# Two-layer conditioned transformer backbone with attention, gMLP and gated convolutional feed-forward

A Trainium2 kernel in Tile, and a series of changes to it. Each change is traced through the code, then its result is given.

The kernel keeps 384 tokens feature-major in eight tiles `x[k]` and runs attention, a feed-forward network, a gMLP mixer and a second feed-forward network over them. Large products use `mac`, which takes each operand as a high and a low float32r part and issues three matmuls. Weights stream through rotating slots (`st` 3, `hi` 5, `lo` 5, `adw` 4), and the eight PSUM banks are divided over `ps_mm` (3), `ps_sc` (2), `ps_ta`, `ps_tb` and `ps_ad` (1 each). The scope `written` keeps the PE, Activation, DVE and SP instructions of most of the attention stage in the order of the code, while Tile inserts the waits for data and slots. In the opening part, `turn_x` transposes the token-major `xs` into the `acc` banks, `copy_x` moves them to `x`, and `shaped` builds the normalised input of the V products.

## The inputs

The reference program's inputs, by name, type and shape:

~~~text
x_prompt: float32 [1, 128, 1024]
x_sample: float32 [1, 256, 1024]
cache_k: float32 [1, 1, 16, 128, 64]
cache_v: float32 [1, 1, 16, 128, 64]
c: float32 [1, 1024]
c_ctx: float32 [1024]
w_ada: float32 [2, 1024, 6144]
b_ada: float32 [2, 6144]
norm_mix_g: float32 [2, 1024]
norm_ffn_g: float32 [2, 1024]
norm_final_g: float32 [1024]
w_qkv: float32 [1, 1024, 3072]
w_attn_out: float32 [1, 1024, 1024]
rpb: float32 [1, 16, 15, 31]
w_gmlp_in: float32 [1, 1024, 4096]
g_gmlp_v: float32 [1, 2048]
w_spatial: float32 [1, 16, 128, 128]
b_spatial: float32 [1, 16, 128]
w_gmlp_out: float32 [1, 2048, 1024]
w_ffn_up: float32 [2, 1024, 5632]
w_ffn_conv: float32 [2, 3, 5632]
b_ffn_conv: float32 [2, 5632]
w_ffn_down: float32 [2, 2816, 1024]
~~~

## The kernel

This version passes the check below.

~~~python
from contextlib import ExitStack
import concourse.bass as bass
import concourse.tile as tile
from concourse import mybir
from concourse.masks import make_identity
from concourse._compat import with_exitstack
F32 = mybir.dt.float32
F32R = mybir.dt.float32r
BF16 = mybir.dt.bfloat16
AF = mybir.ActivationFunctionType
ALU = mybir.AluOpType
AX = mybir.AxisListType
P = 128
D = 1024
KD = D // P
NPR = 128
NSA = 256
NT = NPR + NSA
GROUPS = ((0, 0, NPR), (1, NPR, NT))
HD = 64
NPAIR = 8
E2 = 2048
NG = 16
FF = 2816
KF = FF // P
EPS = 1e-6
FAR = 1e30
SM, CM, GM, SF, CF, GF = range(6)
O_MIXG, O_FFNG, O_FIN, O_GV, O_CW, O_CB = 0, 16, 32, 40, 56, 320
NPRM = 408
ADA_BUFS = 4
@with_exitstack
def backbone(ctx: ExitStack, tc: tile.TileContext, x_in, cond_in, condr_in, b_ada_in, prm_in,
             ckT_in, cv_in, wsT_in, bs_in, rpb_in, w_ada, w_ada0, w_adaT, w_qk, w_v, w_o, w_gu, w_gv,
             w_gout, w_up, w_down, y_out, skT_out, sv_out):
    nc = tc.nc
    PSUM = bass.MemoryType.PSUM
    cst = ctx.enter_context(tc.tile_pool(name="cst", bufs=1))
    stg = ctx.enter_context(tc.tile_pool(name="stg", bufs=3))
    whp = ctx.enter_context(tc.tile_pool(name="whp", bufs=5))
    wlp = ctx.enter_context(tc.tile_pool(name="wlp", bufs=5))
    adp = ctx.enter_context(tc.tile_pool(name="adp", bufs=ADA_BUFS))
    hp = ctx.enter_context(tc.tile_pool(name="hp", bufs=1))
    tmp = ctx.enter_context(tc.tile_pool(name="tmp", bufs=1))
    ps_mm = ctx.enter_context(tc.tile_pool(name="ps_mm", bufs=3, space=PSUM))
    ps_sc = ctx.enter_context(tc.tile_pool(name="ps_sc", bufs=2, space=PSUM))
    ps_ta = ctx.enter_context(tc.tile_pool(name="ps_ta", bufs=1, space=PSUM))
    ps_tb = ctx.enter_context(tc.tile_pool(name="ps_tb", bufs=1, space=PSUM))
    ps_ad = ctx.enter_context(tc.tile_pool(name="ps_ad", bufs=1, space=PSUM))
    def bank(pool):
        return pool.tile([P, 512], F32, name="bank", tag="bank")
    written = tc.manual_schedule(engines={mybir.EngineType.PE, mybir.EngineType.Activation,
                                          mybir.EngineType.DVE, mybir.EngineType.SP})
    written.__enter__()
    xs = [wlp.tile([P, D], F32R, name="lo", tag="lo").bitcast(F32) for _ in range(3)]
    for b in range(3):
        (nc.sync, nc.scalar)[b % 2].dma_start(xs[b], x_in[b])
    x = [cst.tile([P, NT], F32, name=f"x{k}") for k in range(KD)]
    cond = cst.tile([P, KD, 2], F32, name="cond")
    nc.gpsimd.dma_start(cond, cond_in)
    b_ada = cst.tile([P, 2, 48], F32, name="b_ada")
    nc.gpsimd.dma_start(b_ada, b_ada_in)
    prm = cst.tile([P, NPRM], F32, name="prm")
    nc.gpsimd.dma_start(prm, prm_in)
    zero = cst.tile([P, 1], F32, name="zero")
    nc.vector.memset(zero, 0.0)
    nc.scalar.activation(zero, zero, AF.Silu)
    fill = cst.tile([P, 512], BF16, name="fill")
    nc.vector.memset(fill, 1.0)
    cond_s = cst.tile([P, KD, 32], F32, name="cond_s")
    nc.vector.memset(cond_s, 0.0)
    ident = cst.tile([P, P], F32, name="ident")
    make_identity(nc, ident)
    ones = cst.tile([P, P], F32, name="ones")
    nc.vector.memset(ones, 1.0)
    mhalf = cst.tile([P, 4], F32, name="mhalf")
    nc.vector.memset(mhalf, -0.5)
    def col(o):
        return prm[:, o:o + 1]
    def load(src, ahead=0):
        a, b = src.shape[1], src.shape[2]
        n = a * b
        st = stg.tile([P, 1024], F32, name="st", tag="st")
        hi = whp.tile([P, 1024], F32R, name="hi", tag="hi")
        nc.sync.dma_start(st[:, :n].rearrange("p (a b) -> p a b", b=b), src)
        lo = wlp.tile([P, 1024], F32R, name="lo", tag="lo")
        with tc.high_priority(ahead):
            nc.scalar.copy(hi[:, :n], st[:, :n])
            nc.vector.tensor_tensor(lo[:, :n], st[:, :n], hi[:, :n].bitcast(F32), ALU.subtract)
        return (hi[:, :n].rearrange("p (a b) -> p a b", b=b),
                lo[:, :n].rearrange("p (a b) -> p a b", b=b))
    def mac(out, a, b, start, stop):
        nc.tensor.matmul(out, a[0], b[0], start=start, stop=False)
        nc.tensor.matmul(out, a[0], b[1], start=False, stop=False)
        nc.tensor.matmul(out, a[1], b[0], start=False, stop=stop)
    def split(hi, lo, src):
        nc.scalar.copy(hi, src)
        nc.vector.tensor_tensor(lo, src, hi.bitcast(F32), ALU.subtract)
    mods = [cst.tile([P, 6, KD, 2], F32, name=f"mod{l}") for l in range(2)]
    def gain(l, pc, ks):
        g = (O_MIXG if pc == CM else O_FFNG) + 8 * l
        n = ks.stop - ks.start
        nc.vector.scalar_tensor_tensor(
            mods[l][:, pc, ks], mods[l][:, pc, ks], 1.0,
            prm[:, g + ks.start:g + ks.stop].unsqueeze(2).to_broadcast([P, n, 2]),
            ALU.add, ALU.mult)
    def ada_load(f, late=False):
        w = []
        for hf in range(2):
            st = adp.tile([P, D], F32, name="adw", tag="adw")
            if late:
                nc.vector.memset(st[:, 0:1], 0.0)
            w.append(st.rearrange("p (a b) -> p a b", b=256))
            nc.sync.dma_start(w[hf], w_ada0[f, hf])
        return w
    def ada_products(w):
        pa = bank(ps_ad)
        for kk in range(4):
            for hf in range(2):
                for q in range(2):
                    j = 2 * hf + q
                    nc.tensor.matmul(pa[32 * j:32 * j + 32, 0:P], cond_s[:, 4 * hf + kk, :],
                                     w[hf][:, kk, P * q:P * q + P], start=(kk == 0),
                                     stop=(kk == 3), tile_position=(0, 32 * j))
        sb = tmp.tile([P, 256], F32, name="ada_sb", tag="ada_sb")
        nc.scalar.copy(sb[:, :P], pa[:, :P])
        return sb
    def ada_turned(f, sb, tp):
        nc.tensor.transpose(tp[:, :P], sb[:, :P], ident)
        t = tp[:, :P].rearrange("p (h q r) -> p h q r", h=2, r=32)
        m = mods[0][:, 0:2, f]
        nc.vector.tensor_tensor(m, t[:, 0, :, 0:2],
                                b_ada[:, 0, 0:16].rearrange("p (q k) -> p q k", q=2)[:, :, f]
                                .unsqueeze(2).to_broadcast([P, 2, 2]), ALU.add)
        nc.vector.tensor_tensor(m, m, t[:, 1, :, 0:2], ALU.add)
        gain(0, CM, slice(f, f + 1))
    class Ada:
        def __init__(self):
            order = [(0, GM), (0, SF), (0, CF)]
            self.todo = [(l, pc, k) for l, pc in order for k in range(KD)]
            self.ready = []
            self.pa = self.done = None
        def load(self, n):
            for _ in range(n):
                if len(self.ready) == ADA_BUFS or not self.todo:
                    return
                l, pc, k = self.todo.pop(0)
                t = adp.tile([P, D], F32, name="adw", tag="adw")
                nc.sync.dma_start(t, w_ada[k * P:(k + 1) * P, (pc - GM) * D:(pc - GM + 1) * D])
                self.ready.append((l, pc, k, t))
        def run(self, n):
            for _ in range(n):
                if not self.ready:
                    self.load(1)
                self.one(*self.ready.pop(0))
        def one(self, l, pc, k, t):
            self.flush()
            if k == 0:
                self.pa = bank(ps_ad)
            for j in range(4):
                nc.tensor.matmul(self.pa[32 * j:32 * j + 32, 0:256], cond_s[:, k, :],
                                 t[:, 256 * j:256 * j + 256], start=(k == 0),
                                 stop=(k == KD - 1), tile_position=(0, 32 * j))
            if k == KD - 1:
                sb = tmp.tile([P, 256], F32, name="ada_sb", tag="ada_sb")
                nc.scalar.copy(sb, self.pa[:, 0:256])
                self.done = (l, pc, sb)
        def flush(self):
            if self.done is None:
                return
            l, pc, sb = self.done
            self.done = None
            tp = bank(ps_tb)
            for b in range(2):
                nc.tensor.transpose(tp[:, b * P:(b + 1) * P], sb[:, b * P:(b + 1) * P], ident)
            m = mods[l][:, pc]
            nc.vector.tensor_tensor(
                m.rearrange("p (j b) c -> p j b c", b=2),
                tp[:, 0:256].rearrange("p (b j r) -> p j b r", b=2, r=32)[:, :, :, 0:2],
                b_ada[:, l, pc * 8:pc * 8 + 8].rearrange("p (j b) -> p j b", b=2)
                .unsqueeze(3).to_broadcast([P, 4, 2, 2]), ALU.add)
            if pc == CF:
                gain(l, pc, slice(0, KD))
    ada = Ada()
    class AdaV:
        def __init__(self):
            self.cs = self.junk = None
            def both(l, p, q):
                return [(l, pc, k) for k in range(KD) for pc in (p, q)]
            def one(l, p):
                return [(l, p, k) for k in range(KD)]
            self.todo = (both(1, SM, CM)[:8]
                         + [t for k in range(KD) for t in ((0, GF, k), both(1, SM, CM)[8 + k])]
                         + one(1, GM) + both(1, SF, CF) + one(1, GF))
        def start(self, pool):
            self.cs = [pool.tile([P, D], F32, name=f"cs{c}") for c in range(2)]
            self.junk = pool.tile([P, D], BF16, name="junk")
            for c in range(2):
                nc.sync.dma_start(self.cs[c], condr_in[c:c + 1, :].partition_broadcast(P))
                nc.scalar.activation(self.cs[c], self.cs[c], AF.Silu)
        def run(self, n):
            for _ in range(n):
                l, pc, k = self.todo.pop(0)
                t = adp.tile([P, D], F32, name="adw", tag="adw")
                nc.sync.dma_start(t, w_adaT[l, pc, k])
                m = mods[l][:, pc, k]
                for c in range(2):
                    tc.keep_in_program_order(nc.vector.tensor_tensor_reduce(
                        self.junk, t, self.cs[c], 1.0, 0.0, ALU.mult, ALU.add, m[:, c:c + 1]))
                nc.vector.tensor_scalar(m, m, b_ada[:, l, pc * 8 + k:pc * 8 + k + 1], None, ALU.add)
                if pc in (CM, CF):
                    gain(l, pc, slice(k, k + 1))
    ada_v = AdaV()
    def mod(l, pc, k, c):
        return mods[l][:, pc, k, c:c + 1]
    sq = {}
    def square(k, tag="t384", apart=True):
        sq["last"] = None
        if k == 0:
            sq["acc"] = tmp.tile([P, NT], F32, name="sqacc", tag="sqacc")
            nc.scalar.activation(sq["acc"], x[k], AF.Square)
            return
        t = tmp.tile([P, NT], F32, name="t384", tag=tag, bufs=2 if tag == "t384" else 1)
        nc.scalar.activation(t, x[k], AF.Square)
        if k < KD - 1 or not apart:
            nc.vector.tensor_tensor(sq["acc"], sq["acc"], t, ALU.add)
        else:
            sq["last"] = t
    def sums(pin=False, between=None):
        ss = bank(ps_tb)
        srcs = [src for src in (sq["acc"], sq["last"]) if src is not None]
        for i, src in enumerate(srcs):
            if i and between is not None:
                between()
            for b in range(3):
                mm = nc.tensor.matmul(ss[:, 2 * b:2 * b + 2], src[:, b * P:(b + 1) * P], ones[:, 0:2],
                                 start=(i == 0 and b == 0), stop=(i == len(srcs) - 1 and b == 2))
                if pin:
                    tc.keep_in_program_order(mm)
        return ss
    def inverse(ss):
        v = tmp.tile([P, 4], F32, name="rv", tag="rv", bufs=2)
        return rsqrt(ss[:, 0:6].rearrange("p (b c) -> p b c", c=2)[:, :, 0], v[:, 0:3], 1.0 / D)
    def rms():
        return spread(inverse(sums()))
    def spread(r):
        R = bank(ps_tb)
        for b in range(3):
            mm = nc.tensor.matmul(R[:, b * P:(b + 1) * P], r[:, b:b + 1].to_broadcast([P, P]), ident,
                                  start=True, stop=True)
        return R
    def rsqrt(src, v, scale):
        n = v.shape[1]
        nc.vector.tensor_scalar(v, src, scale, EPS, ALU.mult, ALU.add)
        y = tmp.tile([P, 4], F32, name="ry", tag="ry", bufs=2)[:, :n]
        nc.gpsimd.tensor_tensor(y, v, mhalf[:, :n], ALU.pow)
        t = tmp.tile([P, 4], F32, name="rt", tag="rt", bufs=2)[:, :n]
        nc.vector.tensor_tensor(t, y, y, ALU.mult)
        nc.vector.scalar_tensor_tensor(t, t, -0.5, v, ALU.mult, ALU.mult)
        r = tmp.tile([P, 4], F32, name="rr", tag="rr", bufs=2)[:, :n]
        nc.vector.scalar_tensor_tensor(r, t, 1.5, y, ALU.add, ALU.mult)
        return r
    hhi = hp.tile([P, KD, NT + 2], F32R, name="hhi")
    hlo = hp.tile([P, KD, NT + 2], F32R, name="hlo")
    def modulated(l, shift, scale, k, R):
        u = tmp.tile([P, NT], F32, name="t384", tag="t384", bufs=2)
        for c, a, b in GROUPS:
            nc.vector.scalar_tensor_tensor(u[:, a:b], x[k][:, a:b], mod(l, scale, k, c),
                                           R[:, a:b], ALU.mult, ALU.mult)
            nc.scalar.activation(hhi[:, k, a:b], u[:, a:b], AF.Identity,
                                 bias=mod(l, shift, k, c))
            nc.vector.scalar_tensor_tensor(hlo[:, k, a:b], u[:, a:b], mod(l, shift, k, c),
                                           hhi[:, k, a:b].bitcast(F32),
                                           ALU.add, ALU.subtract)
    def early(nxt, k):
        l, shift, scale = nxt
        split(hhi[:, k, NT:], hlo[:, k, NT:], mods[l][:, shift, k])
        for c, a, b in GROUPS:
            g = mod(l, scale, k, c)
            nc.scalar.activation(hhi[:, k, a:b], x[k][:, a:b], AF.Copy, scale=g)
            nc.vector.scalar_tensor_tensor(hlo[:, k, a:b], x[k][:, a:b], g,
                                           hhi[:, k, a:b].bitcast(F32), ALU.mult, ALU.subtract)
    def norm_first(nxt, units):
        w = [load(u) for u in units]
        Rp = rms()
        R = tmp.tile([P, NT], F32, name="R0", tag="R0")
        nc.scalar.copy(R, Rp[:, :NT])
        ps = [bank(q) for q in (ps_mm, ps_mm, ps_sc, ps_ta)[:len(w)]]
        for k in range(KD):
            for wi, p in zip(w, ps):
                mac(p[:, :NT + 2], wsel(wi, k, slice(0, P)), h(k, slice(0, NT + 2)),
                    k == 0, k == KD - 1)
        for k in range(KD):
            modulated(*nxt, k, R)
        return ps, R
    def late(ps, R, wkp):
        t = wkp.tile([P, NT], F32, name="lt", tag="lt")
        c = wkp.tile([P, 2], F32, name="lc", tag="lc")
        nc.vector.tensor_tensor(t, ps[:, :NT], R, ALU.mult)
        nc.vector.tensor_copy(c, ps[:, NT:NT + 2])
        return t, c
    def h(k, s=slice(0, NT)):
        return hhi[:, k, s], hlo[:, k, s]
    def residual(l, gate, m, ps, nxt=None):
        for c, a, b in GROUPS:
            nc.vector.scalar_tensor_tensor(x[m][:, a:b], ps[:, a:b], mod(l, gate, m, c),
                                           x[m][:, a:b], ALU.mult, ALU.add)
        square(m, apart=nxt is None)
        if nxt is not None:
            early(nxt, m)
        if l == 1 and gate == GF:
            nc.scalar.activation(x[m], x[m], AF.Copy, scale=col(O_FIN + m))
    def wsel(w, k, s):
        return w[0][:, k, s], w[1][:, k, s]
    def attention(pool, wkp):
        mask = pool.tile([P, 64], F32, name="mask")
        nc.gpsimd.memset(mask, 0.0)
        for rr in range(2):
            mk = mask[64 * rr:64 * rr + 64]
            nc.gpsimd.affine_select(out=mk[:, 0:48], in_=mk[:, 0:48], pattern=[[1, 48]],
                                    compare_op=ALU.is_ge, fill=FAR, base=8,
                                    channel_multiplier=-1)
            nc.gpsimd.affine_select(out=mk[:, 16:64], in_=mk[:, 16:64], pattern=[[-1, 48]],
                                    compare_op=ALU.is_ge, fill=FAR, base=7 - 16,
                                    channel_multiplier=1)
        V = pool.tile([P, 3, D], F32, name="V")
        cv = pool.tile([P, D], F32, name="cv")
        ohi = [pool.tile([P, NT], F32R, name=f"ohi{t}") for t in range(NPAIR)]
        olo = [pool.tile([P, NT], F32R, name=f"olo{t}") for t in range(NPAIR)]
        acc = [bank(q) for q in (ps_mm, ps_mm, ps_mm, ps_sc, ps_sc, ps_ta)]
        idle = bank(ps_ad)
        def busy(n, o):
            for _ in range(n):
                nc.tensor.matmul(o, fill[:, 0:P], fill, start=True, stop=True)
        def v_load(k):
            st = stg.tile([P, 1024], F32, name="st", tag="st")
            nc.sync.dma_start(st, w_v[k])
            return st
        def v_high(st):
            hi = whp.tile([P, 1024], F32R, name="hi", tag="hi")
            lo = wlp.tile([P, 1024], F32R, name="lo", tag="lo")
            nc.scalar.copy(hi, st)
            return st, hi, lo
        def v_low(w, a=0, b=1024):
            st, hi, lo = w
            nc.vector.tensor_tensor(lo[:, a:b], st[:, a:b], hi[:, a:b].bitcast(F32), ALU.subtract)
        def shaped(k, R, between=None):
            u = tmp.tile([P, NT], F32, name="t384", tag="t384", bufs=2)
            for c, a, b in GROUPS:
                nc.vector.scalar_tensor_tensor(u[:, a:b], x[k][:, a:b], mod(0, CM, k, c),
                                               R[:, a:b], ALU.mult, ALU.mult)
                nc.scalar.activation(hhi[:, k, a:b], u[:, a:b], AF.Identity, bias=mod(0, SM, k, c))
            if between is not None:
                between()
            for c, a, b in GROUPS:
                nc.vector.scalar_tensor_tensor(hlo[:, k, a:b], u[:, a:b], mod(0, SM, k, c),
                                               hhi[:, k, a:b].bitcast(F32), ALU.add, ALU.subtract)
        def turn_x(k, o, bs):
            for b in bs:
                nc.tensor.transpose(o[:, b * P:b * P + P], xs[b][:, k * P:k * P + P], ident)
        def copy_x(k, o):
            (nc.scalar.copy if k % 2 else nc.vector.tensor_copy)(x[k], o[:, :NT])
        aw = {0: ada_load(0)}
        st = [v_load(0)]
        busy(8, idle)
        ssq = tmp.tile([P, 4], F32, name="ssq", tag="ssq")
        junk = whp.tile([P, D], F32R, name="hi", tag="hi").bitcast(F32)
        for b in range(3):
            if b == 1:
                jv = whp.tile([P, D], F32R, name="hi", tag="hi").bitcast(F32)
                nc.vector.tensor_tensor_reduce(jv, xs[b], xs[b], 1.0, 0.0, ALU.mult, ALU.add, ssq[:, b:b + 1])
            else:
                nc.scalar.activation(junk, xs[b], AF.Square, accum_out=ssq[:, b:b + 1])
            for k in range(6):
                turn_x(k, acc[k], (b,))
            busy(1, idle)
        nc.scalar.activation(cond_s[:, :, 0:2], cond, AF.Silu)
        r = rsqrt(ssq[:, 0:3], tmp.tile([P, 4], F32, name="rv", tag="rv", bufs=2)[:, 0:3], 1.0 / D)
        aw[1] = ada_load(1, True)
        st.append(v_load(1))
        for k in range(6):
            copy_x(k, acc[k])
        busy(4, idle)
        Rp = spread(r)
        sb = ada_products(aw.pop(0))
        aw[2] = ada_load(2)
        st.append(v_load(2))
        for k in (6, 7):
            turn_x(k, acc[k - 2], range(3))
        w = v_high(st.pop(0))
        ada_turned(0, sb, acc[5][:, NT:512])
        shaped(0, Rp, lambda: v_low(w, 0, 512))
        R = tmp.tile([P, NT], F32, name="R0", tag="R0")
        nc.scalar.copy(R, Rp[:, :NT])
        for k in (6, 7):
            copy_x(k, acc[k - 2])
        v_low(w, 512, 1024)
        busy(5, acc[3])
        def v_part(k, w, parts):
            hl = [p.rearrange("p (a b) -> p a b", b=D) for p in w[1:]]
            for half, b in parts:
                mac(acc[3 * half + b], h(k, slice(b * P, (b + 1) * P)),
                    (hl[0][:, 0, 512 * half:512 * half + 512], hl[1][:, 0, 512 * half:512 * half + 512]),
                    k == 0, k == KD - 1)
        def v_out(half):
            for b in range(3):
                (nc.scalar.copy if b != 1 else nc.vector.tensor_copy)(
                    V[:, b, 512 * half:512 * half + 512], acc[3 * half + b])
        parts = [(half, b) for half in range(2) for b in range(3)]
        for k in range(KD - 1):
            if k:
                w2 = v_high(st.pop(0))
                v_low(w2)
            v_part(k, w, parts[:1])
            sb = ada_products(aw.pop(k + 1))
            if k + 3 < KD:
                aw[k + 3] = ada_load(k + 3)
                st.append(v_load(k + 3))
            v_part(k, w, parts[1:2])
            ada_turned(k + 1, sb, bank(ps_tb))
            if not k:
                w2 = v_high(st.pop(0))
            shaped(k + 1, R, None if k else lambda: v_low(w2))
            v_part(k, w, parts[2:])
            w = w2
        allm = slice(0, P)
        HS = (slice(0, HD), slice(HD, P))
        KPARTS = ((V[:, 1], 0), (cv, 256), (V[:, 2], 512))
        def weights():
            for t in range(NPAIR):
                yield w_qk[1, t]
                yield w_qk[0, t]
            yield from (w_o[m] for m in range(KD))
        coming = weights()
        staged, units = [], []
        def fetch():
            src = next(coming, None)
            if src is None:
                return
            st = stg.tile([P, 1024], F32, name="st", tag="st")
            nc.sync.dma_start(st.rearrange("p (a b) -> p a b", b=P), src)
            staged.append(st)
        def ready():
            st = staged.pop(0)
            hi = whp.tile([P, 1024], F32R, name="hi", tag="hi")
            lo = wlp.tile([P, 1024], F32R, name="lo", tag="lo")
            split(hi, lo, st)
            fetch()
            units.append(tuple(p.rearrange("p (a b) -> p a b", b=P) for p in (hi, lo)))
        def products():
            w, p = units.pop(0), bank(ps_mm)
            for k in range(KD):
                mac(p[:, :NT], wsel(w, k, allm), h(k), k == 0, k == KD - 1)
            return p
        def cache(t):
            kT = wkp.tile([P, 512], F32, name="kT", tag="kT", bufs=1)
            nc.sync.dma_start(kT[:, 256:384], ckT_in[:, t, :])
            return kT
        def keys(t, kT, p):
            nc.scalar.copy(kT[:, 0:256], p[:, 0:256])
            nc.scalar.copy(kT[:, 384:512], p[:, 256:384])
            nc.gpsimd.dma_start(skT_out[:, t, :], kT[:, 0:NPR])
            k = [wkp.tile([P, 512], F32R, name=n, tag=n) for n in ("khi", "klo")]
            split(*k, kT)
            return k
        def queries(p):
            q = [wkp.tile([P, NT], F32R, name=n, tag=n) for n in ("qhi", "qlo")]
            s = -HD ** -0.5
            nc.scalar.activation(q[0], p[:, :NT], AF.Copy, scale=s)
            nc.vector.scalar_tensor_tensor(q[1], p[:, :NT], s, q[0].bitcast(F32), ALU.mult, ALU.subtract)
            return q
        bt = pool.tile([P, 2, 5, P], F32, name="bt")
        nc.gpsimd.memset(bt[:, :, 1], 0.0)
        nc.gpsimd.memset(bt[:, :, 3], 0.0)
        def bias_load(t):
            btr = wkp.tile([P, 2, 219], F32, name="btr", tag="btr", bufs=1)
            for rr in range(2):
                nc.sync.dma_start(
                    btr[64 * rr:64 * rr + 64],
                    bass.AP(rpb_in.tensor, rpb_in.offset + 2 * t * 465 + (5 - rr) * 31 - 48,
                            [[1, 64], [465, 2], [1, 219]]))
            return btr
        def bias(btr):
            for hh in range(2):
                v = btr[:, hh]
                slots = bass.AP(v.tensor, v.offset, [v.ap[0], (62, 3), (31, 2), (1, 64)])
                nc.vector.tensor_tensor(
                    bt[:, hh, 0::2].rearrange("p g (j c) -> p g j c", j=2),
                    mask.unsqueeze(1).unsqueeze(1).to_broadcast([P, 3, 2, 64]),
                    slots[:, :, :, ::-1], ALU.subtract)
        def scores(b, q, k, sc):
            for cols, qs, ks in ((slice(0, NT), NPR + b * P, slice(NPR, 512)),
                                 (slice(NT, 512), 0, slice(0, NPR)))[:2 - b]:
                for i, (qp, kp) in enumerate(((0, 0), (0, 1), (1, 0))):
                    for hh in range(2):
                        nc.tensor.matmul(sc[hh][:, cols], q[qp][HS[hh], qs:qs + P], k[kp][HS[hh], ks],
                                         start=i == 0, stop=i == 2)
        def exps(b, sc, pr, pc):
            st = wkp.tile([P, 3, 4], F32, name="st", tag="st", bufs=4)
            for hh in range(2):
                nc.vector.tensor_tensor_reduce(
                    sc[hh][:, :NT], sc[hh][:, :NT],
                    bt[:, hh, 2 - 2 * b:5 - 2 * b].rearrange("p g c -> p (g c)"),
                    1.0, 3e38, ALU.add, ALU.min, st[:, 0, hh:hh + 1])
            todo = [(pr[hh][:, b], sc[hh][:, :NT]) for hh in range(2)]
            if b == 0:
                for hh in range(2):
                    nc.vector.tensor_reduce(st[:, 0, 2 + hh:3 + hh], sc[hh][:, NT:512], AX.X, ALU.min)
                    todo.append((pc[hh], sc[hh][:, NT:512]))
            for i, (dst, src) in enumerate(todo):
                nc.scalar.activation(dst, src, AF.Exp, bias=st[:, 0, i:i + 1], scale=-1.0,
                                     accum_out=st[:, 1, i:i + 1])
            return st, [dst for dst, _ in todo]
        def normalized(st, ps):
            nc.vector.reciprocal(st[:, 2, :len(ps)], st[:, 1, :len(ps)])
            for i, p in enumerate(ps):
                nc.vector.tensor_scalar(p, p, st[:, 2, i:i + 1], None, ALU.mult)
        def turn(pr, pc):
            ta, tb = bank(ps_ta), bank(ps_tb)
            for g in range(3):
                for b in range(2):
                    o = g * 256 + b * P
                    nc.tensor.transpose((ta[:, o:o + P] if g < 2 else tb[:, o - 512:o - 512 + P]),
                                        pr[:, b, g * P:g * P + P], ident)
            nc.tensor.transpose(tb[:, 256:384], pc, ident)
            return ta, tb
        def turned(hh, two):
            pT = wkp.tile([P, 896], F32, name="pT", tag=f"pT{hh}", bufs=1)
            nc.scalar.copy(pT[:, 0:512], two[0])
            nc.scalar.copy(pT[:, 512:896], two[1][:, :384])
            return pT
        def values(t, pT, pool=ps_mm):
            pv = bank(pool)
            def part(hh, cols, vv, o, n, start, stop):
                nc.tensor.matmul(pv[64 * hh:64 * hh + 64, cols], vv[:, P * t + 64 * hh:P * t + 64 * hh + 64],
                                 pT[hh][:, o:o + n], start=start, stop=stop, tile_position=(0, 64 * hh))
            for i, (vv, o) in enumerate(KPARTS):
                for hh in range(2):
                    part(hh, slice(NPR, NT), vv, o, 256, i == 0, i == 2)
            for hh in range(2):
                part(hh, slice(0, NPR), V[:, 0], 768, 128, True, True)
            split(ohi[t], olo[t], pv[:, :NT])
        for _ in range(3):
            fetch()
        kT, btr = cache(0), bias_load(0)
        nc.sync.dma_start(cv, cv_in)
        ada.load(3)
        ready()
        v_part(KD - 1, w, parts[:3])
        v_out(0)
        v_part(KD - 1, w, parts[3:])
        ready()
        v_out(1)
        nc.gpsimd.dma_start(sv_out, V[:, 0, :])
        p = products()
        K = keys(0, kT, p)
        p = products()
        ready()
        bias(btr)
        Q = queries(p)
        old = None
        for t in range(NPAIR):
            last = t == NPAIR - 1
            pr = [wkp.tile([P, 2, NT], F32, name="pr", tag="pr", bufs=4) for _ in range(2)]
            pc = [wkp.tile([P, NPR], F32, name="pc", tag="pc", bufs=4) for _ in range(2)]
            sc = [bank(ps_sc) for _ in range(2)]
            scores(0, Q, K, sc)
            if not last:
                kT, btr = cache(t + 1), bias_load(t + 1)
            e = exps(0, sc, pr, pc)
            if old is not None:
                two = turn(*old[0])
            normalized(*e)
            if old is not None:
                pT = [turned(0, two)]
            if not last:
                p = products()
            ready()
            sc = [bank(ps_mm if last else ps_sc) for _ in range(2)]
            scores(1, Q, K, sc)
            if last:
                ada.run(3)
            else:
                K = keys(t + 1, kT, p)
            e = exps(1, sc, pr, pc)
            if old is not None:
                pT.append(turned(1, turn(*old[1])))
            normalized(*e)
            if not last:
                p = products()
                ready()
                bias(btr)
                Q = queries(p)
                if old is not None:
                    values(t - 1, pT)
                ada.run(3)
                ada.load(3)
                old = [(pr[hh], pc[hh]) for hh in range(2)]
        out = {}
        def output(m, ks, pool=None):
            if m not in out:
                out[m] = (units.pop(0), bank(pool))
            for k in ks:
                mac(out[m][1][:, :NT], wsel(out[m][0], k, allm), (ohi[k], olo[k]), k == 0, k == KD - 1)
        output(0, range(6), ps_mm)
        ready()
        values(6, pT, ps_sc)
        output(1, range(6), ps_sc)
        ready()
        pT = [turned(0, turn(pr[0], pc[0]))]
        output(0, (6,))
        output(1, (6,))
        pT.append(turned(1, turn(pr[1], pc[1])))
        output(2, range(7), ps_mm)
        ready()
        values(7, pT)
        output(3, range(7), ps_sc)
        ada.flush()
        for m in range(4):
            output(m, (7,))
            residual(0, GM, m, out[m][1], (0, SF, CF))
            if m == 1:
                ready()
        written.__exit__(None, None, None)
        for m in range(4, KD):
            output(m, range(KD), ps_mm if m % 2 else ps_sc)
            if m < KD - 2:
                ready()
            residual(0, GM, m, out[m][1], (0, SF, CF))
    def conv(l, i, ps, wkp, tag):
        t = wkp.tile([P, NT], F32, name=tag, tag=tag)
        cw = [col(O_CW + (l * 3 + j) * 44 + i) for j in range(3)]
        nc.scalar.activation(t, ps[:, :NT], AF.Identity, bias=col(O_CB + l * 44 + i), scale=cw[1])
        for _, a, b in GROUPS:
            nc.vector.scalar_tensor_tensor(t[:, a + 1:b], ps[:, a:b - 1], cw[0], t[:, a + 1:b],
                                           ALU.mult, ALU.add)
            nc.vector.scalar_tensor_tensor(t[:, a:b - 1], ps[:, a + 1:b], cw[2], t[:, a:b - 1],
                                           ALU.mult, ALU.add)
        return t
    def ffn(l, pool, wkp, fill):
        ahi = [pool.tile([P, NT], F32R, name=f"ahi{i}") for i in range(KF)]
        alo = [pool.tile([P, NT], F32R, name=f"alo{i}") for i in range(KF)]
        allm = slice(0, P)
        def gate(i, pg, pv):
            g = conv(l, i, pg, wkp, "cg")
            v = conv(l, KF + i, pv, wkp, "cv")
            nc.scalar.activation(g, g, AF.Silu)
            nc.vector.tensor_tensor(g, g, v, ALU.mult)
            nc.scalar.copy(ahi[i], g)
            nc.vector.tensor_tensor(alo[i], g, ahi[i].bitcast(F32), ALU.subtract)
        order = [j for i in range(KF) for j in (i, KF + i)]
        ps, R = norm_first((l, SF, CF), [w_up[l, j] for j in order[:4]])
        def joined(p):
            t, c = late(p, R, wkp)
            for i, a, b in GROUPS:
                nc.scalar.activation(t[:, a:b], t[:, a:b], AF.Identity, bias=c[:, i:i + 1])
            return t
        for i in range(2):
            gate(i, joined(ps[2 * i]), joined(ps[2 * i + 1]))
        for n, j in enumerate(order[4:], 4):
            i = n // 2
            w = load(w_up[l, j], 50)
            ps.append(bank(ps_mm if i % 2 == 0 else ps_sc))
            for k in range(KD):
                mac(ps[n][:, :NT], wsel(w, k, allm), h(k), k == 0, k == KD - 1)
            if n % 2:
                gate(i, ps[n - 1], ps[n])
                if fill and 5 <= i < 21 and i % 2:
                    ada_v.run(1)
        for m in range(KD):
            ada_v.run(2 if fill else 1)
            ps = bank(ps_mm if m % 2 else ps_sc)
            for k0, kn in ((0, 8), (8, 8), (16, 6)):
                w = load(w_down[l, m, :, k0:k0 + kn, :])
                for kk in range(kn):
                    k = k0 + kk
                    mac(ps[:, :NT], wsel(w, kk, allm), (ahi[k], alo[k]), k == 0, k == KF - 1)
            residual(l, GF, m, ps, (1, SM, CM) if l == 0 else None)
    def gmlp(pool, wkp):
        vn = [pool.tile([P, 3, 512], F32, name="vn", tag="q", bufs=5) for _ in range(4)]
        bst = pool.tile([P, 3, 4, 6], F32, name="bst")
        mv = pool.tile([P, 3, 2], F32, name="mv")
        mhi = [pool.tile([P, NT], F32R, name=f"mhi{g}") for g in range(NG)]
        mlo = []
        ps, R = norm_first((1, SM, CM), [w_gu[g] for g in range(4)])
        us = []
        for g in range(4):
            t, c = late(ps[g], R, wkp)
            u = pool.tile([P, NT], F32, name=f"u{g}")
            for i, a, b in GROUPS:
                nc.scalar.activation(u[:, a:b], t[:, a:b], AF.Gelu_apprx_tanh, bias=c[:, i:i + 1])
            us.append(u)
        for q in range(4):
            acc = [bank(ps_mm) for _ in range(3)]
            for s in range(4):
                w = load(w_gv[q, s])
                for kk in range(2):
                    k = 2 * s + kk
                    for b in range(3):
                        mac(acc[b], h(k, slice(b * P, (b + 1) * P)), wsel(w, kk, slice(0, 512)),
                            k == 0, k == KD - 1)
            ada_v.run(3)
            for b in range(3):
                d = vn[q][:, b, :]
                nc.scalar.activation(d, acc[b], AF.Gelu_apprx_tanh)
                nc.vector.bn_stats(bst[:, b, q, :], d)
        for b in range(3):
            nc.vector.bn_aggr(mv[:, b, :], bst[:, b])
        rstd = rsqrt(mv[:, :, 1], tmp.tile([P, 4], F32, name="rv", tag="rv", bufs=2)[:, 0:3], 1.0)
        for q in range(4):
            for b in range(3):
                d = vn[q][:, b, :]
                nc.vector.tensor_scalar(d, d, mv[:, b, 0:1], rstd[:, b:b + 1],
                                        ALU.subtract, ALU.mult)
        allm = slice(0, P)
        def u_part(g):
            w = load(w_gu[g])
            pu = bank(ps_mm)
            for k in range(KD):
                mac(pu[:, :NT], wsel(w, k, allm), h(k), k == 0, k == KD - 1)
            u = wkp.tile([P, NT], F32, name="u", tag="u", bufs=2)
            nc.scalar.activation(u, pu[:, :NT], AF.Gelu_apprx_tanh)
            us.append(u)
        u_part(4)
        for g in range(NG):
            if g % 2 == 0:
                ws = wkp.tile([P, 2, P], F32, name="ws", tag="ws")
                nc.sync.dma_start(ws, wsT_in[:, g:g + 2, :])
                bs = wkp.tile([P, 2, P], F32, name="bs", tag="bs")
                nc.sync.dma_start(bs, bs_in[g:g + 2, :].partition_broadcast(P))
            u = us[g]
            pm = bank(ps_sc)
            for b in range(3):
                nc.tensor.matmul(pm[:, b * P:b * P + P], vn[g // 4][:, b, (g % 4) * P:(g % 4) * P + P],
                                 ws[:, g % 2, :], start=True, stop=True)
            m = wkp.tile([P, 3, P], F32, name="m", tag="m")
            nc.vector.scalar_tensor_tensor(
                m, pm[:, :NT].rearrange("p (b c) -> p b c", c=P), col(O_GV + g),
                bs[:, g % 2, :].unsqueeze(1).to_broadcast([P, 3, P]), ALU.mult, ALU.add)
            m2 = m.rearrange("p b c -> p (b c)")
            nc.vector.tensor_tensor(m2, m2, u, ALU.mult)
            if g % 4 == 0:
                lo4 = pool.tile([P, 4, NT], F32R, name="mlo", tag="q", bufs=5)
            mlo.append(lo4[:, g % 4, :])
            split(mhi[g], mlo[g], m2)
            if 4 < g + 1 < NG:
                u_part(g + 1)
            if g > 3 and g % 2:
                ada_v.run(1)
        for m in range(KD):
            if m < 6:
                ada_v.run(1)
            ps = bank(ps_mm if m % 2 else ps_sc)
            for k0 in (0, 8):
                w = load(w_gout[m, :, k0:k0 + 8, :])
                for kk in range(KD):
                    k = k0 + kk
                    mac(ps[:, :NT], wsel(w, kk, allm), (mhi[k], mlo[k]), k == 0, k == NG - 1)
            residual(1, GM, m, ps, (1, SF, CF))
    with tc.tile_pool(name="att", bufs=1) as pool, tc.tile_pool(name="attw", bufs=2) as wkp:
        attention(pool, wkp)
    csp = ctx.enter_context(tc.tile_pool(name="cs", bufs=1))
    ada_v.start(csp)
    with tc.tile_pool(name="ffn0", bufs=1) as pool, tc.tile_pool(name="ffn0w", bufs=2) as wkp:
        ffn(0, pool, wkp, True)
    with tc.tile_pool(name="gm", bufs=1) as pool, tc.tile_pool(name="gmw", bufs=2) as wkp:
        gmlp(pool, wkp)
    with tc.tile_pool(name="ffn1", bufs=1) as pool, tc.tile_pool(name="ffn1w", bufs=2) as wkp:
        ffn(1, pool, wkp, False)
    with tc.tile_pool(name="fin", bufs=1) as pool:
        turned = [[bank(q) for q in two] for two in ((ps_ta, ps_ad), (ps_sc, ps_sc), (ps_mm, ps_mm))]
        def turn(ks):
            for k in ks:
                for b in range(3):
                    o = (k % 4) * P
                    tc.keep_in_program_order(nc.tensor.transpose(
                        turned[b][k // 4][:, o:o + P], x[k][:, b * P:(b + 1) * P], ident))
        r = inverse(sums(True, lambda: turn(range(3))))
        turn(range(3, KD))
        for b in range(3):
            for half in range(2):
                y = pool.tile([P, 512], F32, name=f"y{b}{half}")
                if half:
                    nc.scalar.activation(y, turned[b][half], AF.Copy, scale=r[:, b:b + 1])
                else:
                    nc.vector.tensor_scalar(y, turned[b][half], r[:, b:b + 1], None, ALU.mult)
                (nc.sync, nc.scalar)[half].dma_start(y_out[b, :, 512 * half:512 * half + 512], y)
def _layout(inp):
    import numpy as np
    A = {n: np.asarray(a) for n, a in inp.items()}
    def feat(a):
        a = a.reshape(a.shape[:-1] + (a.shape[-1] // P, P))
        return np.moveaxis(a, -1, 0)
    xx = np.concatenate([A["x_prompt"][0], A["x_sample"][0]], axis=0)
    cond = feat(np.stack([A["c_ctx"], A["c"][0]])).transpose(0, 2, 1)
    prm = np.concatenate([
        feat(A["norm_mix_g"]).reshape(P, -1), feat(A["norm_ffn_g"]).reshape(P, -1),
        feat(A["norm_final_g"]), feat(A["g_gmlp_v"][0]),
        feat(A["w_ffn_conv"]).reshape(P, -1), feat(A["b_ffn_conv"]).reshape(P, -1)], axis=1)
    ckT = A["cache_k"][0, 0].reshape(NPAIR, 2, P, HD).transpose(1, 3, 0, 2).reshape(P, NPAIR, P)
    cv = A["cache_v"][0, 0].transpose(1, 0, 2).reshape(P, D)
    wsT = A["w_spatial"][0].transpose(2, 0, 1)
    def units(w):
        k, m = w.shape
        return w.reshape(k // P, P, m // P, P).transpose(2, 1, 0, 3)
    w_qkv, w_gin, w_ada = A["w_qkv"][0], A["w_gmlp_in"][0], A["w_ada"]
    w_ada0 = w_ada[0, :, :2 * D].reshape(2, 4, P, 2, KD, P).transpose(4, 0, 2, 1, 3, 5)
    w_adaT = w_ada.reshape(2, D, 6, KD, P).transpose(0, 2, 3, 4, 1)
    return {
        "x": xx.reshape(3, P, D), "cond": cond, "condr": np.stack([A["c_ctx"], A["c"][0]]),
        "b_ada": feat(A["b_ada"]), "prm": prm, "ckT": ckT, "cv": cv,
        "wsT": wsT, "bs": A["b_spatial"][0], "rpb": A["rpb"][0, :, :, ::-1], "w_ada": w_ada[0, :, 2 * D:5 * D],
        "w_ada0": w_ada0.reshape(KD, 2, P, 4, 256), "w_adaT": w_adaT,
        "w_qk": units(w_qkv[:, :2 * D]).reshape(2, NPAIR, P, KD, P),
        "w_v": w_qkv[:, 2 * D:].reshape(KD, P, 2, 512),
        "w_o": units(A["w_attn_out"][0]),
        "w_gu": units(w_gin[:, :E2]),
        "w_gv": w_gin[:, E2:].reshape(4, 2, P, 4, 512).transpose(3, 0, 2, 1, 4),
        "w_gout": units(A["w_gmlp_out"][0]),
        "w_up": np.stack([units(w) for w in A["w_ffn_up"]]),
        "w_down": np.stack([units(w) for w in A["w_ffn_down"]]),
    }
_OUTS = (("y", (3, P, D)), ("skT", (P, NPAIR, NPR)), ("sv", (P, D)))
def kernel(**inputs):
    import numpy as np
    import concourse.bacc as bacc
    from concourse.bass_utils import run_bass_kernel_spmd
    nc = bacc.Bacc("TRN2", target_bir_lowering=False, num_devices=1)
    arrays, args = {}, []
    for name, a in _layout(inputs).items():
        a = np.ascontiguousarray(a)
        arrays[f"in_{name}"] = a
        args.append(nc.dram_tensor(f"in_{name}", a.shape, mybir.dt.from_np(a.dtype),
                                   kind="ExternalInput").ap())
    for name, shape in _OUTS:
        args.append(nc.dram_tensor(f"out_{name}", shape, F32, kind="ExternalOutput").ap())
    with tile.TileContext(nc) as tc:
        backbone(tc, *args)
    r = run_bass_kernel_spmd(nc, [arrays], core_ids=[0]).results[0]
    y = r["out_y"].reshape(NT, D)
    sk = r["out_skT"].reshape(2, HD, NPAIR, NPR).transpose(2, 0, 3, 1).reshape(1, 1, 16, NPR, HD)
    sv = r["out_sv"].reshape(NPR, 16, HD).transpose(1, 0, 2).reshape(1, 1, 16, NPR, HD)
    return (np.ascontiguousarray(y[:NPR])[None], np.ascontiguousarray(y[NPR:])[None],
            np.ascontiguousarray(sk), np.ascontiguousarray(sv))
~~~

## The check

Each version is built for the chip and then run in the instruction-level simulator with its race detector on. The run must end, and the outputs must be finite and agree with the reference within bounds. A version can fail by a data race (a PSUM bank conflict among them), a semaphore race, a deadlock, NaN or inf, wrong values, a read of memory that it has not written, or a refusal by the build. The simulator fills memory that was never written with NaN and refuses most reads of bytes that still belong to an earlier tile. Tile gives a tile its slot at its first write; tiles of one tag take their slots in the order in which the code first writes them, while other ready work may be reordered; a deadlock over slots is found when the kernel is built.

## Change 1, to the kernel above

~~~diff
--- before.py
+++ after.py
@@ -329,9 +329,9 @@
         olo = [pool.tile([P, NT], F32R, name=f"olo{t}") for t in range(NPAIR)]
         acc = [bank(q) for q in (ps_mm, ps_mm, ps_mm, ps_sc, ps_sc, ps_ta)]
         idle = bank(ps_ad)
-        def busy(n, o):
+        def busy(n):
             for _ in range(n):
-                nc.tensor.matmul(o, fill[:, 0:P], fill, start=True, stop=True)
+                nc.tensor.matmul(idle, fill[:, 0:P], fill, start=True, stop=True)
         def v_load(k):
             st = stg.tile([P, 1024], F32, name="st", tag="st")
             nc.sync.dma_start(st, w_v[k])
@@ -362,7 +362,7 @@
             (nc.scalar.copy if k % 2 else nc.vector.tensor_copy)(x[k], o[:, :NT])
         aw = {0: ada_load(0)}
         st = [v_load(0)]
-        busy(8, idle)
+        busy(8)
         ssq = tmp.tile([P, 4], F32, name="ssq", tag="ssq")
         junk = whp.tile([P, D], F32R, name="hi", tag="hi").bitcast(F32)
         for b in range(3):
@@ -373,14 +373,14 @@
                 nc.scalar.activation(junk, xs[b], AF.Square, accum_out=ssq[:, b:b + 1])
             for k in range(6):
                 turn_x(k, acc[k], (b,))
-            busy(1, idle)
+            busy(1)
         nc.scalar.activation(cond_s[:, :, 0:2], cond, AF.Silu)
-        r = rsqrt(ssq[:, 0:3], tmp.tile([P, 4], F32, name="rv", tag="rv", bufs=2)[:, 0:3], 1.0 / D)
         aw[1] = ada_load(1, True)
         st.append(v_load(1))
+        r = rsqrt(ssq[:, 0:3], tmp.tile([P, 4], F32, name="rv", tag="rv", bufs=2)[:, 0:3], 1.0 / D)
         for k in range(6):
             copy_x(k, acc[k])
-        busy(4, idle)
+        busy(4)
         Rp = spread(r)
         sb = ada_products(aw.pop(0))
         aw[2] = ada_load(2)
@@ -395,7 +395,7 @@
         for k in (6, 7):
             copy_x(k, acc[k - 2])
         v_low(w, 512, 1024)
-        busy(5, acc[3])
+        busy(5)
         def v_part(k, w, parts):
             hl = [p.rearrange("p (a b) -> p a b", b=D) for p in w[1:]]
             for half, b in parts:
~~~

The change makes every busy call write the idle bank, where the last call wrote acc[3], and moves rsqrt after ada_load(1, True) and v_load(1). Two things are to be checked: whether the vector memset of ada_load(1, True), now ahead of rsqrt, gets its adw slot without waiting on r, and whether idle owns the single ps_ad buffer at every busy call, ada_products also drawing from ps_ad.

`adp` has 4 `adw` slots, and `ada_load(0)` fills two. The two `nc.vector.memset(st[:, 0:1], 0.0)` of `ada_load(1, True)` take the third and fourth without waiting for a release, and they read neither `ssq` nor `r`. `v_load(1)` takes the second of 3 `st` slots. DVE therefore gets through this place in the new order too.

`ps_ad` has 1 buffer, which `idle` takes at `busy(8)`. A tile's release depends on all its accessors, and the last `busy(5)` is now one of them. `written` keeps PE in code order, where `sb = ada_products(aw.pop(0))` stands before `busy(5)`.

The first matmul of `ada_products` needs a buffer for `pa`: 1 exists, `idle` holds it. `idle` is released only after `busy(5)`, and `busy(5)` stands behind that matmul, so the circle is closed. The blocked matmuls are also the readers of the two `aw[0]` tiles. With `aw[1]` holding the other two `adw` slots, the DMA of `ada_load(2)` waits as well, and the build deadlocks.

Verdict: it deadlocks.

Result: the version deadlocked.

~~~text
DeadlockException: Deadlock detected!
Tile adw_270 (needed by I-271, InstDMACopy from kernel.py::114) is waiting for a slot of tag 'adw' (without tag= or offset=, a tile's tag is its name) of pool 'adp' (bufs=4); all of that tag's slots are held by adw_178, adw_180, adw_220, adw_223.
Tile bank_251 (needed by I-252, InstMatmult from kernel.py::122) is waiting for a slot of tag 'bank' (without tag= or offset=, a tile's tag is its name) of pool 'ps_ad' (bufs=1); all of that tag's slots are held by bank_177.
If the tiles on a line above must be live at the same time, raise bufs= for their tag or give some of them another tag.
  line 837, in kernel: with tile.TileContext(nc) as tc:
~~~

## Change 2, to the kernel above

~~~diff
--- before.py
+++ after.py
@@ -332,8 +332,10 @@
         def busy(n, o):
             for _ in range(n):
                 nc.tensor.matmul(o, fill[:, 0:P], fill, start=True, stop=True)
-        def v_load(k):
+        def v_load(k, late=False):
             st = stg.tile([P, 1024], F32, name="st", tag="st")
+            if late:
+                nc.vector.memset(st[:, 0:1], 0.0)
             nc.sync.dma_start(st, w_v[k])
             return st
         def v_high(st):
@@ -374,28 +376,26 @@
             for k in range(6):
                 turn_x(k, acc[k], (b,))
             busy(1, idle)
+        st = [v_load(0, True)]
         nc.scalar.activation(cond_s[:, :, 0:2], cond, AF.Silu)
         r = rsqrt(ssq[:, 0:3], tmp.tile([P, 4], F32, name="rv", tag="rv", bufs=2)[:, 0:3], 1.0 / D)
         aw[1] = ada_load(1, True)
         st.append(v_load(1))
-        for k in range(6):
-            copy_x(k, acc[k])
-        busy(4, idle)
-        Rp = spread(r)
+        copy_x(0, acc[0])
+        copy_x(1, acc[1])
         sb = ada_products(aw.pop(0))
         aw[2] = ada_load(2)
         st.append(v_load(2))
-        for k in (6, 7):
-            turn_x(k, acc[k - 2], range(3))
         w = v_high(st.pop(0))
+        Rp = spread(r)
         ada_turned(0, sb, acc[5][:, NT:512])
         shaped(0, Rp, lambda: v_low(w, 0, 512))
         R = tmp.tile([P, NT], F32, name="R0", tag="R0")
         nc.scalar.copy(R, Rp[:, :NT])
-        for k in (6, 7):
-            copy_x(k, acc[k - 2])
         v_low(w, 512, 1024)
-        busy(5, acc[3])
+        for k in range(2, 6):
+            copy_x(k, acc[k])
+        busy(6, acc[0])
         def v_part(k, w, parts):
             hl = [p.rearrange("p (a b) -> p a b", b=D) for p in w[1:]]
             for half, b in parts:
@@ -421,7 +421,12 @@
             if not k:
                 w2 = v_high(st.pop(0))
             shaped(k + 1, R, None if k else lambda: v_low(w2))
-            v_part(k, w, parts[2:])
+            v_part(k, w, parts[2:4])
+            if k < 2:
+                o = bank(ps_tb)
+                turn_x(6 + k, o, range(3))
+                copy_x(6 + k, o)
+            v_part(k, w, parts[4:])
             w = w2
         allm = slice(0, P)
         HS = (slice(0, HD), slice(HD, P))
~~~

The change adds a second, late v_load(0), reorders the x copies around spread and ada_products, and transposes x[6] and x[7] through ps_tb inside the V loop. Two things are to be checked: whether the lo tag of wlp has a slot for each v_low while turn_x still reads xs, and whether the ps_tb bank o is free when written and copied to x[6] and x[7] before shaped reads them.

`xs` holds 3 of the 5 `lo` slots until `turn_x` for `x[7]` in trip `k = 1`. `v_low(w, 0, 512)` takes the fourth and `v_low(w2)` of trip 0 the fifth. The `v_low(w2)` of trip 1 reuses the slot of trip 0's `w`, whose last readers are `v_part(k, w, parts[4:])` of trip 0. All that PE needs for them is written before trip 1, among it `turn_x(6 + k, o, range(3))` of trip 0, the copies out of `acc[4]` and `acc[5]`, and `shaped(0, ...)`; so is all DVE work behind these. No circle forms, and trip 2 finds further slots released.

The one `ps_tb` buffer goes from `Rp`, last read by `nc.scalar.copy(R, Rp[:, :NT])`, to the bank of `ada_turned(1, ...)`. That bank's DVE reads precede `copy_x(6 + k, o)`, so `o` comes free for its 3 transposes. Trip 1 repeats this for `x[7]`. `shaped` reads `x[6]` in trip 5 and `x[7]` in trip 6, after both copies.

The last `busy(1, idle)` precedes `ada_products`, so `pa` gets `ps_ad`. The tile of the first `v_load(0)` has no reader, so its `st` slot comes free for `v_load(2)` once its DMA is done.

Verdict: it passes the check.

Result: the version passed the check.

## Change 3, on top of change 2

~~~diff
--- before.py
+++ after.py
@@ -363,7 +363,6 @@
         def copy_x(k, o):
             (nc.scalar.copy if k % 2 else nc.vector.tensor_copy)(x[k], o[:, :NT])
         aw = {0: ada_load(0)}
-        st = [v_load(0)]
         busy(8, idle)
         ssq = tmp.tile([P, 4], F32, name="ssq", tag="ssq")
         junk = whp.tile([P, D], F32R, name="hi", tag="hi").bitcast(F32)
@@ -381,8 +380,10 @@
         r = rsqrt(ssq[:, 0:3], tmp.tile([P, 4], F32, name="rv", tag="rv", bufs=2)[:, 0:3], 1.0 / D)
         aw[1] = ada_load(1, True)
         st.append(v_load(1))
-        copy_x(0, acc[0])
-        copy_x(1, acc[1])
+        for k in range(6):
+            copy_x(k, acc[k])
+        busy(4, idle)
+        Rp = spread(r)
         sb = ada_products(aw.pop(0))
         aw[2] = ada_load(2)
         st.append(v_load(2))
~~~

The change drops the first v_load(0) and, before ada_products, copies all six acc banks, runs busy(4, idle) and calls spread(r), keeping the later spread(r) and copies. Two things are to be checked: whether the second spread(r) can take the single ps_tb buffer after the first Rp, and whether acc[2] to acc[5] still hold the transposed x in their first NT columns at the second copy_x calls.

`spread(r)` writes a `ps_tb` bank with 3 matmuls and returns it. The name `Rp` is bound again before any line reads the first bank, so that bank's only accessors are its own 3 matmuls. It is released when they finish, and the second `spread(r)` follows on PE with nothing else holding the single buffer. `shaped(0, Rp, ...)` and `nc.scalar.copy(R, Rp[:, :NT])` read the second bank. The added `busy(4, idle)` stands before `ada_products`, so `idle` has no later accessor and `pa` obtains `ps_ad`.

`turn_x` fills columns 0 to 383 of each `acc` bank. Between the two rounds of copies the only writer into those banks is `ada_turned(0, sb, acc[5][:, NT:512])`, which names columns 384 to 511. The Trainium skill, page "PSUM — Partial Sum Buffer", states that a starting matmul clears a bank's status bits but leaves bytes it does not write. `busy(6, acc[0])` comes after the copies. `x[2]` to `x[5]` thus receive the same values twice, before `shaped` reads them in trips 1 to 4.

Verdict: it passes the check.

Result: the version passed the check.

## Change 4, to the kernel above

~~~diff
--- before.py
+++ after.py
@@ -222,19 +222,18 @@
             return
         t = tmp.tile([P, NT], F32, name="t384", tag=tag, bufs=2 if tag == "t384" else 1)
         nc.scalar.activation(t, x[k], AF.Square)
-        if k < KD - 1 or not apart:
+        if k < KD - 1:
             nc.vector.tensor_tensor(sq["acc"], sq["acc"], t, ALU.add)
         else:
             sq["last"] = t
     def sums(pin=False, between=None):
         ss = bank(ps_tb)
-        srcs = [src for src in (sq["acc"], sq["last"]) if src is not None]
-        for i, src in enumerate(srcs):
+        for i, src in enumerate((sq["acc"], sq["last"])):
             if i and between is not None:
                 between()
             for b in range(3):
                 mm = nc.tensor.matmul(ss[:, 2 * b:2 * b + 2], src[:, b * P:(b + 1) * P], ones[:, 0:2],
-                                 start=(i == 0 and b == 0), stop=(i == len(srcs) - 1 and b == 2))
+                                 start=(i == 0 and b == 0), stop=(i == 1 and b == 2))
                 if pin:
                     tc.keep_in_program_order(mm)
         return ss
@@ -305,7 +304,7 @@
         for c, a, b in GROUPS:
             nc.vector.scalar_tensor_tensor(x[m][:, a:b], ps[:, a:b], mod(l, gate, m, c),
                                            x[m][:, a:b], ALU.mult, ALU.add)
-        square(m, apart=nxt is None)
+        square(m)
         if nxt is not None:
             early(nxt, m)
         if l == 1 and gate == GF:
@@ -375,9 +374,9 @@
                 turn_x(k, acc[k], (b,))
             busy(1, idle)
         nc.scalar.activation(cond_s[:, :, 0:2], cond, AF.Silu)
-        r = rsqrt(ssq[:, 0:3], tmp.tile([P, 4], F32, name="rv", tag="rv", bufs=2)[:, 0:3], 1.0 / D)
         aw[1] = ada_load(1, True)
         st.append(v_load(1))
+        r = rsqrt(ssq[:, 0:3], tmp.tile([P, 4], F32, name="rv", tag="rv", bufs=2)[:, 0:3], 1.0 / D)
         for k in range(6):
             copy_x(k, acc[k])
         busy(4, idle)
~~~

The change keeps the last square apart in sq["last"] for every sums call, has sums always read both sources, and moves rsqrt after ada_load(1, True) and v_load(1). Two things are to be checked: whether sq["last"] holds the square of x[7] in a live t384 slot at every sums call, and whether the memset of ada_load(1, True), now ahead of rsqrt, gets its adw slot without waiting on r.

Every `sums` call follows eight `residual` calls with `m` from 0 to 7, and each calls `square(m)`. `square(0)` starts `sq["acc"]`, 1 to 6 are added to it, and `square(7)` stores its `t` in `sq["last"]`. `t384` has 2 slots, and the next writer of that tag in the code is `modulated`, which comes after `rms()` in `norm_first`; after the last layer there is none. The tile's release depends on all its accessors, so it stays live until `sums` reads it.

`sums` issues 6 matmuls into one bank, with `start` only on the first. The Trainium skill, page "PSUM — Partial Sum Buffer", says such a start clears the written bits of the whole bank in the written quadrants. The other two column pairs then overwrite in the first pass, and the `sq["last"]` pass adds to all three.

`ada_load(0)` uses 2 of 4 `adw` slots, so the two memsets of `ada_load(1, True)` take the free pair and never read `r`. `rsqrt` reads `ssq` and `mhalf`, both written earlier in the code. `busy(5, acc[3])` still leaves `idle` without an accessor after `ada_products`.

Verdict: it passes the check.

Result: the version passed the check.

## Change 5, on top of change 2

~~~diff
--- before.py
+++ after.py
@@ -363,7 +363,6 @@
         def copy_x(k, o):
             (nc.scalar.copy if k % 2 else nc.vector.tensor_copy)(x[k], o[:, :NT])
         aw = {0: ada_load(0)}
-        st = [v_load(0)]
         busy(8, idle)
         ssq = tmp.tile([P, 4], F32, name="ssq", tag="ssq")
         junk = whp.tile([P, D], F32R, name="hi", tag="hi").bitcast(F32)
@@ -387,6 +386,7 @@
         aw[2] = ada_load(2)
         st.append(v_load(2))
         w = v_high(st.pop(0))
+        busy(1, idle)
         Rp = spread(r)
         ada_turned(0, sb, acc[5][:, NT:512])
         shaped(0, Rp, lambda: v_low(w, 0, 512))
~~~

The change removes the first v_load(0) and adds busy(1, idle) after ada_products and v_high, just before spread(r). Two things are to be checked: whether st is bound and holds the w_v tiles in order of k when v_high pops it, and whether idle owns the single ps_ad buffer at the added busy call, given the bank pa that ada_products takes from ps_ad.

`st = [v_load(0, True)]` stands after the `for b in range(3)` loop and before `st.append(v_load(1))`, and no line in between uses the list. `v_load(2)` is appended next, so `v_high(st.pop(0))` pops `w_v[0]`, and the trips pop 1, 2 and onward. Three loads fit the 3 `st` slots, so this place holds.

`idle` takes the only `ps_ad` buffer at `busy(8, idle)`. Its release depends on all its accessors, the last of which is now the added `busy(1, idle)`. Under `written`, PE keeps code order, and `sb = ada_products(aw.pop(0))` stands before that call.

The first matmul of `ada_products` writes `pa` and so needs the buffer: 1 exists, 0 are free. `idle` frees it only after the added `busy(1, idle)`, which stands behind that same matmul on PE. Neither can go first. The stalled matmuls are the readers of the two `aw[0]` tiles, and `aw[1]` holds the other 2 of 4 `adw` slots, so the DMA of `ada_load(2)` has no slot either. The build deadlocks.

Verdict: it deadlocks.

Result: the version deadlocked.

~~~text
DeadlockException: Deadlock detected!
Tile bank_240 (needed by I-241, InstMatmult from kernel.py::122) is waiting for a slot of tag 'bank' (without tag= or offset=, a tile's tag is its name) of pool 'ps_ad' (bufs=1); all of that tag's slots are held by bank_177.
Tile adw_259 (needed by I-260, InstDMACopy from kernel.py::114) is waiting for a slot of tag 'adw' (without tag= or offset=, a tile's tag is its name) of pool 'adp' (bufs=4); all of that tag's slots are held by adw_178, adw_180, adw_230, adw_233.
If the tiles on a line above must be live at the same time, raise bufs= for their tag or give some of them another tag.
  line 842, in kernel: with tile.TileContext(nc) as tc:
~~~

## Change 6, on top of change 2

~~~diff
--- before.py
+++ after.py
@@ -363,7 +363,6 @@
         def copy_x(k, o):
             (nc.scalar.copy if k % 2 else nc.vector.tensor_copy)(x[k], o[:, :NT])
         aw = {0: ada_load(0)}
-        st = [v_load(0)]
         busy(8, idle)
         ssq = tmp.tile([P, 4], F32, name="ssq", tag="ssq")
         junk = whp.tile([P, D], F32R, name="hi", tag="hi").bitcast(F32)
@@ -392,10 +391,10 @@
         shaped(0, Rp, lambda: v_low(w, 0, 512))
         R = tmp.tile([P, NT], F32, name="R0", tag="R0")
         nc.scalar.copy(R, Rp[:, :NT])
+        for k in (6, 7):
+            copy_x(k, acc[k - 2])
         v_low(w, 512, 1024)
-        for k in range(2, 6):
-            copy_x(k, acc[k])
-        busy(6, acc[0])
+        busy(5, acc[3])
         def v_part(k, w, parts):
             hl = [p.rearrange("p (a b) -> p a b", b=D) for p in w[1:]]
             for half, b in parts:
~~~

The change removes the first v_load(0), replaces the copies of x[2] to x[5] with copies from acc[4] and acc[5] into x[6] and x[7], and points the last busy at acc[3]. Two things are to be checked: whether x[6] and x[7] hold their own transposed columns when shaped reads them, and whether x[2] to x[5] are written before shaped reads them.

`turn_x(k, acc[k], (b,))` runs for `k` 0 to 5, so `acc[4]` and `acc[5]` hold the columns of `x[4]` and `x[5]`. The new `copy_x(k, acc[k - 2])` puts those into `x[6]` and `x[7]`. The V loop still runs `turn_x(6 + k, o, range(3))` and `copy_x(6 + k, o)` in trips 0 and 1, which overwrite both tiles with their own columns. `shaped` reads them in trips 5 and 6, so this wrong copy is replaced in time.

In the version it starts from, `x[0]` and `x[1]` are copied before `ada_products`, and `x[2]` to `x[5]` only by `for k in range(2, 6)`. That loop is now gone, and no other line writes these four tiles before `shaped` reads them.

`shaped(0, ...)` and trip 0's `shaped(1, ...)` read written tiles. Trip 1 calls `shaped(k + 1, R, ...)` with index 2, whose first `nc.vector.scalar_tensor_tensor` reads `x[k][:, a:b]` of `x[2]`. It is the first of the four to be met: the read finds memory that was never written.

Verdict: it reads memory that it has not written, or goes out of bounds.

Result: the version read memory that it had not written, or went out of bounds.

~~~text
RuntimeError: Attempt to read data for sbuf tensor x2_101 (id: 11) accessed memory that's uninitialized
~~~

## Change 7, on top of change 2

~~~diff
--- before.py
+++ after.py
@@ -363,7 +363,6 @@
         def copy_x(k, o):
             (nc.scalar.copy if k % 2 else nc.vector.tensor_copy)(x[k], o[:, :NT])
         aw = {0: ada_load(0)}
-        st = [v_load(0)]
         busy(8, idle)
         ssq = tmp.tile([P, 4], F32, name="ssq", tag="ssq")
         junk = whp.tile([P, D], F32R, name="hi", tag="hi").bitcast(F32)
@@ -421,12 +420,7 @@
             if not k:
                 w2 = v_high(st.pop(0))
             shaped(k + 1, R, None if k else lambda: v_low(w2))
-            v_part(k, w, parts[2:4])
-            if k < 2:
-                o = bank(ps_tb)
-                turn_x(6 + k, o, range(3))
-                copy_x(6 + k, o)
-            v_part(k, w, parts[4:])
+            v_part(k, w, parts[2:])
             w = w2
         allm = slice(0, P)
         HS = (slice(0, HD), slice(HD, P))
~~~

The change removes the first v_load(0) and the in-loop turn_x and copy_x through ps_tb, joining the remaining v_part calls into one. Two things are to be checked: whether st is bound and yields the w_v tiles in order of k to v_high, and whether x[6] and x[7] are written before shaped reads them.

`st = [v_load(0, True)]` binds the list after the transposes, and `v_load(1)`, `v_load(2)` and `v_load(k + 3)` append in rising order. `v_high(st.pop(0))` is called once before the loop, once in trip 0 and once at the head of each trip from 1 to 6, which takes `w_v[0]` to `w_v[7]` in turn. Three loads are outstanding at the start, against 3 `st` slots. The list is right without the removed line.

The loop before it transposes only `k` 0 to 5 into `acc`. `copy_x(0, acc[0])`, `copy_x(1, acc[1])` and `for k in range(2, 6)` write `x[0]` to `x[5]`. In the version it starts from, `copy_x(6 + k, o)` in trips 0 and 1 is the only writer of `x[6]` and `x[7]` before `shaped` reads them, and the change removes it.

`shaped(k + 1, R, ...)` reads `x[1]` to `x[5]` in trips 0 to 4. In trip 5 its `nc.vector.scalar_tensor_tensor` reads `x[6]`, which no instruction has written. `x[7]` has the same fault but is due only in trip 6, so the read of `x[6]` fails first.

Verdict: it reads memory that it has not written, or goes out of bounds.

Result: the version read memory that it had not written, or went out of bounds.

~~~text
RuntimeError: Attempt to read data for sbuf tensor x6_105 (id: 15) accessed memory that's uninitialized
~~~
